# A change to a kernel

A Trainium2 kernel in raw Bass. Each change is traced through the code before it is run; then its result is given, and at the end why.

## The inputs

From the reference program:

~~~python
D_MODEL = 1024
BATCH = 1
SEQ = 512
DEPTH = 2
GRID_W = 64
CTX_LEN = 256
EPS = 1e-6
F_MIN = 1e-6
A_HEAD_DIM = 128
A_HEADS = D_MODEL // (2 * A_HEAD_DIM)
A_WIDTH = A_HEADS * A_HEAD_DIM
HGRN_CHUNK = 64
B_GROUPS = 4
B_WIDTH = D_MODEL - A_WIDTH
B_GROUP_DIM = B_WIDTH // B_GROUPS
B_CHUNK = 128
EV_IN = 5 * A_WIDTH + 2 * B_WIDTH
C_WIDTH = D_MODEL // 4
C_GROUPS = 4
C_GROUP_DIM = C_WIDTH // C_GROUPS
MLA_V_DIM = 128
MLA_HEADS = (D_MODEL - C_WIDTH) // MLA_V_DIM
MLA_NOPE = 128
MLA_ROPE = 64
MLA_QK = MLA_NOPE + MLA_ROPE
Q_LORA = 384
KV_LORA = 256
OD_IN = C_WIDTH + Q_LORA + KV_LORA + MLA_ROPE
ROPE_THETA = 10000.0
ATTN_BLOCK = 128
D_FF = 2816
CONV_W = 3
DEPTH_2 = 1
DN_HEADS = 8
DN_DK = 128
DN_DV = 128
DN_QK_WIDTH = DN_HEADS * DN_DK
DN_WIDTH = DN_HEADS * DN_DV
CONV_K = 4
CHUNK = 64
DIL_CONFIGS = ((128, 1), (512, 4), (2048, 16))
HEADS_PER_GROUP = 4
ATTN_HEADS = HEADS_PER_GROUP * len(DIL_CONFIGS)
ATTN_HEAD_DIM = 64
N_IN = sum(IN_SPLITS)
def setup_inputs(seed=0):
    out = dict(first_inputs(seed))
    for name, value in second_inputs(seed + 1).items():
        if name != "x":
            out[name + "_2"] = value
    return out
def setup_inputs(seed=0):
    import zlib
    import numpy as np
    out = dict(_drawn_inputs(seed))
    spreads = {}
    factors = {'ctx': 6.292,
     'norm_mix_w': 7.522,
     'norm_ffn_w': 6.319,
     'ev_onorm_w': 8.0,
     'ev_vnorm_w': 8.0,
     'ev_bs': 3.466,
     'od_qa_norm_w': 8.0,
     'od_w_qb': 2.769,
     'od_kva_norm_w': 8.0,
     'od_q_norm_w': 8.0,
     'od_k_norm_w': 8.0,
     'ffn_conv_b': 8.0,
     'norm_w_2': 7.359,
     'ada_b_2': 8.0,
     'a_log_2': 2.986,
     'dn_norm_w_2': 8.0,
     'final_norm_w_2': 2.781}
    for name, (base, spread) in spreads.items():
        noise = np.random.default_rng([zlib.crc32(name.encode()), seed]).standard_normal(out[name].shape)
        drawn = base * np.exp(spread * noise) if base else spread * noise
        out[name] = jnp.asarray(drawn.astype(out[name].dtype))
    for name, factor in factors.items():
        out[name] = (out[name] * factor).astype(out[name].dtype)
    return out
~~~

## The kernel

This version passes the check below. Parts that the changes do not touch are left out, as marked.

~~~python
import concourse.bass as bass
from concourse import mybir
from contextlib import ExitStack
F32 = mybir.dt.float32
F32R = mybir.dt.float32r
ALU = mybir.AluOpType
ACT = mybir.ActivationFunctionType
AX = mybir.AxisListType
P = 128
D = 1024
DT = D // P
CTX = 256
# ... lines 13 to 39 left out
    def keep_busy(self, out, n):
        for _ in range(n):
            self.nc.tensor.matmul(out, self.ident[:, :], self.ident[:, :], start=True, stop=True)
    def signals(self, stage, names):
        new = [self.nc.alloc_semaphore(f"{stage}_{n}") for n in names.split()]
        self.current = self.current + new
        return new
# ... lines 47 to 53 left out
def even(n, a, b):
    return [a + (k + 0.5) * (b - a) / n for k in range(n)]
def merged(*times):
    turns = [(at, t) for t, own in enumerate(times) for at in own]
    return [t for _, t in sorted(turns)]
def weave(order, *programs):
    for t in order:
        next(programs[t], None)
    for program_ in programs:
        for _ in program_:
            pass
class Side:
    def __init__(self, K, c, name, w_t, w_first, first, n, rows, scratch, bias, mod, buffers=None):
        nc = self.nc = K.nc
        self.w_t, self.w_first, self.first, self.n = w_t, w_first, first, n
        self.rows, self.scratch, self.bias, self.mod = rows, scratch, bias, mod
        self.vecs = rows.shape[1]
        self.raw, self.sum = buffers if buffers is not None else (
            c.enter_context(nc.sbuf_tensor(f"{name}_side_raw", [P, 2, D], F32)),
            c.enter_context(nc.sbuf_tensor(f"{name}_side_sum", [P, 2, self.vecs], F32)))
        loaded0, loaded1, self.summed, self.biased = K.signals(
            name, "side_loaded0 side_loaded1 side_summed side_biased")
        self.loaded = [loaded0, loaded1]
# ... lines 77 to 104 left out
        self.K, self.hi, self.lo, self.x, self.segs, self.scales, self.waits = K, hi, lo, x, segs, scales, waits
        self.first = []
        at = 0
        for a, b, scale, shift in segs:
# ... lines 109 to 117 left out
        pair, last = self.PAIR, self.first[-1]
# ... lines 119 to 122 left out
        order = [seg[3] for seg in self.segs] if len(self.segs) > 1 else [self.segs[0][3]] * 2
# ... lines 124 to 126 left out
        for wait in self.waits:
            dve.wait_ge(*wait)
        for out, weight, scale in self.scales:
            nc.vector.tensor_scalar(out, scale, 1.0, None, ALU.add).then_inc(self.one_more, 1)
        for n, (out, weight, scale) in enumerate(self.scales):
# ... lines 132 to 143 left out
        for first, (a, b, scale, shift) in zip(self.first, self.segs):
# ... lines 145 to 155 left out
        for first, (a, b, scale, shift) in zip(self.first, self.segs):
# ... lines 157 to 161 left out
    def __init__(self, K, c, name, w, n, kt, rhs_hi, rhs_lo, t0, T, on_act, on_dve, nxt, extra="", side=None,
                 rms_of=None, acc=None, after=None, split_turn=1, parts=1, then=1, ready=None, scaled=None,
                 makes=None, square=None, rms_ps=None):
        nc = K.nc
        self.K, self.name, self.w, self.n, self.kt, self.T, self.t0 = K, name, w, n, kt, T, t0
        self.nxt, self.side, self.rms_of, self.after, self.parts = nxt, side, rms_of, after, parts
# ... lines 168 to 192 left out
        self.slots = (n + 1) * kt
# ... lines 194 to 196 left out
        K.split_ahead = self.then
# ... lines 198 to 235 left out
        K, n = self.K, self.n
# ... lines 237 to 242 left out
        for _ in range(self.slots):
            yield
    def act(self, act):
        K, nc = self.K, self.K.nc
        def split(i):
            if i >= self.n + self.then:
                return
            g, width = self.tile(i)
            act.wait_ge(K.w_loaded[g % 2], 16 * (g // 2 + 1))
            for wait in self.matmuls_done(i - 2):
                act.wait_ge(*wait)
            nc.scalar.activation(K.whi[:, g % 2, 0:width], K.raw[:, g % 2, 0:width], ACT.Copy).then_inc(K.hi_done, 1)
# ... lines 255 to 281 left out
        K, nc = self.K, self.K.nc
        def split(i):
            if i >= self.n + self.then:
                return
            g, width = self.tile(i)
            dve.wait_ge(K.hi_done, g + 1)
            for wait in self.matmuls_done(i - 2):
                dve.wait_ge(*wait)
            nc.vector.tensor_tensor(K.wlo[:, g % 2, 0:width], K.raw[:, g % 2, 0:width],
                                    K.whi[:, g % 2, 0:width].bitcast(F32), ALU.subtract).then_inc(K.lo_done, 1)
# ... lines 292 to 318 left out
        K, nc = self.K, self.K.nc
# ... lines 320 to 375 left out
def product(K, name, w, n, kt, rhs_hi, rhs_lo, t0, T, on_act, on_dve, nxt, extra="", side=None, rms_of=None,
            busy=0):
# ... lines 378 to 400 left out
def copy_out(K, dst, func, others=()):
# ... lines 402 to 414 left out
def model_norm(K, name, x, t0, T, mods, hi=None, lo=None, plain=None, work=None,
               rows=None, given=True):
# ... lines 417 to 424 left out
        squared, total, logged, rooted, scaled, hi_done, rows_in = K.signals(
            name, "squared total logged rooted scaled hi_done rows_in")
# ... lines 427 to 493 left out
        last = g.K.nc.scalar.activation(dst[:, a:b], dst[:, a:b], ACT.Identity, bias=g.K.shift[:, i % 2, v:v + 1])
    last.then_inc(signal, 1)
def times_roots(g, dve, dst, i):
    K, nc = g.K, g.K.nc
# ... lines 498 to 513 left out
        self.K, self.T, self.conv_w, self.conv_b = K, T, conv_w, conv_b
# ... lines 515 to 613 left out
    def act(self, act):
        act.wait_ge(self.up, 1)
        self.nc.scalar.activation(self.lb[:, 1, :], self.lb[:, 0, :], ACT.Exp).then_inc(self.e_done, 1)
    def dve_first(self, dve):
        self.nc.vector.tensor_tensor(self.lb[:, 0, :], self.lb_cols, self.lb_cols, ALU.subtract).then_inc(self.up, 1)
    def dve(self, dve):
        nc, lb = self.nc, self.lb
        dve.wait_ge(self.e_done, 1)
        nc.vector.reciprocal(lb[:, 2, :], lb[:, 1, :]).then_inc(self.p_inv, 1)
        dve.wait_ge(self.p_inv, 1)
        nc.vector.tensor_tensor(lb[:, 2, :], lb[:, 1, :], lb[:, 2, :], ALU.mult).then_inc(self.p_done, 1)
        dve.wait_ge(self.p_done, 1)
        nc.vector.tensor_tensor(lb[:, 3, :], lb[:, 2, :], lb[:, 2, :], ALU.subtract).then_inc(self.lb_done, 1)
        dve.wait_ge(self.lb_done, 1)
        nc.vector.tensor_scalar(lb[:, 4, :], lb[:, 3, :], -1.0, 1.0, ALU.mult, ALU.add).then_inc(self.ready, 1)
# ... lines 629 to 633 left out
        self.K, self.A, self.x, self.cols, self.mod, self.scale = K, A, x, cols, mod, scale
# ... lines 635 to 637 left out
        G = self.GROUPS
# ... lines 639 to 646 left out
        K.split_ahead = 2
    def sp(self, sp):
        K, A = self.K, self.A
# ... lines 650 to 667 left out
        K, nc, x = self.K, self.nc, self.x
# ... lines 669 to 680 left out
        def split(g):
            act.wait_ge(K.w_loaded[g], 16)
            nc.scalar.activation(K.whi[:, g, 0:D], K.raw[:, g, 0:D], ACT.Copy).then_inc(K.hi_done, 1)
# ... lines 684 to 699 left out
        nc.scalar.activation(rstd, rstd, ACT.Exp, scale=-0.5).then_inc(self.rooted, 1)
# ... lines 701 to 711 left out
        K, nc, x, mod = self.K, self.nc, self.x, self.mod
# ... lines 713 to 747 left out
        def split(g):
            dve.wait_ge(K.hi_done, g + 1)
            nc.vector.tensor_tensor(K.wlo[:, g, 0:D], K.raw[:, g, 0:D], K.whi[:, g, 0:D].bitcast(F32),
                                    ALU.subtract).then_inc(K.lo_done, 1)
# ... lines 752 to 762 left out
        K, nc = self.K, self.nc
# ... lines 764 to 808 left out
    H = A_HEADS
# ... lines 810 to 818 left out
        scaled, floored, turned, v_back = K.signals("pj", "scaled floored turned v_back")
# ... lines 820 to 840 left out
        flow = Flow(K, c, "qvz", w, 4 * H, DT, h_hi, h_lo, 0, TOK, [(0, take)], [(1, forget)], nxt, side=side,
                    acc=acc, ready=[[(start.lo_done, k + 1)] for k in range(DT)])
# ... lines 843 to 864 left out
        order = merged(even(flow.slots, 0, flow.slots),
                       even(2 * n_chunks, (2 * H + 1) * DT, (4 * H - 1) * DT))
# ... lines 867 to 891 left out
        self.K, self.q, self.v, self.z, self.masks_in = K, q, v, z, masks_in
        H = A_HEADS
        self.NL = NL = len(JOINED)
        self.W = W = H * CHUNK
        self.steps, self.first = TOK // CHUNK, CTX // CHUNK
# ... lines 897 to 903 left out
        self.k, self.S, self.state = ([taken(f"{n}{d}", 1, work)[:, 0, :] for d in range(2)]
                                      for n in ("k", "S", "state"))
        self.kt = taken("kt", 1, work)[:, 0, :]
        self.eb_end = [c.enter_context(nc.sbuf_tensor(f"gl_eb_end{d}", [P, H], F32)) for d in range(2)]
        bank = [c.enter_context(nc.psum_tensor(f"gl_bank{m}", [P, 512], F32)) for m in range(4)]
# ... lines 909 to 950 left out
        nc, H, NL, W = self.nc, A_HEADS, self.NL, self.W
# ... lines 952 to 962 left out
        def sums(n):
            d = n % 2
            dve.wait_ge(self.logged, n + 1)
            for h in range(H):
                order = slice(None, None, -1) if d else slice(None)
                b = self.of_z(n)[:, h, order]
                last = nc.vector.tensor_tensor_scan(b, self.K.ones[:, :], b, 0.0, ALU.mult, ALU.add)
            last.then_inc(self.summed, 1)
# ... lines 971 to 1059 left out
        nc, NL = self.nc, self.NL
# ... lines 1061 to 1090 left out
        nc, H, NL = self.nc, A_HEADS, self.NL
# ... lines 1092 to 1151 left out
    TURNS = 12
    def __init__(self, K, c, ws_in, bs_in, weights, out, work, taken):
        nc = self.nc = K.nc
        self.K, self.out, self.weights, self.ws_in, self.bs_in = K, out, weights, ws_in, bs_in
# ... lines 1156 to 1180 left out
        at, _, width = f.banks[part]
# ... lines 1182 to 1196 left out
        nc, K, H = self.nc, self.K, self.HALF
# ... lines 1198 to 1225 left out
        nc, K, H = self.nc, self.K, self.HALF
# ... lines 1227 to 1267 left out
    def dve(self, dve):
        nc, H = self.nc, self.HALF
        for g in range(B_GROUPS):
            for _ in range(6):
                yield
            dve.wait_ge(self.rooted, g + 1)
            nc.vector.scalar_tensor_tensor(out=self.gb[g % 2], in0=self.gb[g % 2], scalar=self.weights[:, g:g + 1],
                                           in1=self.roots, op0=ALU.mult, op1=ALU.mult).then_inc(self.normed, 1)
            for _ in range(6):
                yield
def recurrence_and_mix(K, A, h_hi, h_lo, q, v, z, y_mlp, weights, x, nxt):
    nc = K.nc
    with ExitStack() as c:
# ... lines 1281 to 1293 left out
        flow = Flow(K, c, "uv", A["ev_uv"], 2 * B_GROUPS, DT, h_hi, h_lo, 0, TOK,
                    [(0, cm.gelus)], [(2, cm.gate)],
                    nxt, acc=[c.enter_context(nc.psum_tensor(f"uv_acc{j}", [P, 512], F32)) for j in range(3)], parts=2)
# ... lines 1297 to 1301 left out
        order = merged(flow_times, gl.times(0, 8, 14.3), mix_times)
# ... lines 1303 to 1318 left out
    TURNS = 8
    def __init__(self, K, c, o, g, weights, y_mlp, hi, lo):
        nc = self.nc = K.nc
        self.K, self.o, self.g, self.weights, self.y_mlp, self.hi, self.lo = K, o, g, weights, y_mlp, hi, lo
# ... lines 1323 to 1328 left out
        nc, H, o = self.nc, A_HEADS, self.o
# ... lines 1330 to 1349 left out
        nc, H, o = self.nc, A_HEADS, self.o
# ... lines 1351 to 1373 left out
    def pe(self, pe):
        nc, H = self.nc, A_HEADS
        for h in range(H):
            yield
            if h >= 2:
                pe.wait_ge(self.logged, h - 1)
            self.K.keep_busy(self.ps[h % 2][:, 0:P], (0, 8, 5, 3)[h])
            pe.wait_ge(self.squared, h + 1)
            for col, width in ((256, 256), (512, 512)):
                last = nc.tensor.matmul(self.ps[h % 2][:, col:col + width], self.K.ones[:, :],
                                        self.sq[:, h % 2, col - 256:col - 256 + width], start=True, stop=True)
            last.then_inc(self.total, 1)
            for _ in range(self.TURNS - 1):
                yield
def layer0(K, nc, A, x, x_back, col, cols, mods, mod0, scale1, y_hi, y_lo):
    E = Arena(nc, "st")
# ... lines 1390 to 1392 left out
    with ExitStack() as even_:
        def ev(n, shape, dt=F32, where=even_):
            return where.enter_context(nc.sbuf_tensor("ev_" + n, shape, dt))
        H = A_HEADS
# ... lines 1397 to 1449 left out
    raw, sums = E.at("side_raw", E.ROWS + 12 * D, [P, 2, D]), E.at("side_sum", E.ROWS + 20 * D, [P, 2, 2])
    K.shift = E.at("shift", E.ROWS + 20 * D + 32, [P, 2, 2])
# ... lines 1452 to 1458 left out
        rows_in, rows_done = K.signals("f0", "rows_in rows_done")
# ... lines 1460 to 1494 left out
        order = merged(*times, even(9, begin2 - 2 * t8l + 4, begin2 + 2 * t8))
# ... lines 1496 to 1544 left out
def program(nc, A, out, taps):
    with ExitStack() as ctx:
        K = Core(nc, ctx)
        K.ident = K.keep("ident", [P, P])
        K.ones = K.keep("ones", [P, P])
        K.ones64 = K.keep("ones64", [P, P])
        K.eps = K.keep("eps", [P, 1])
# ... lines 1552 to 1563 left out
        E = Arena(nc, "mid")
# ... lines 1565 to 1705 left out
    def act(self, act):
        nc, NT = self.nc, self.NT
        for m in range(2 * NT):
            yield
            act.wait_ge(self.by_channel, m + 1)
            nc.scalar.activation(self.chan[:, m, :], self.ps_c[:, 0:2 * P],
                                 ACT.Copy).then_inc(self.taken, 1)
        for f in range(2):
            for _ in range(NT):
                yield
            act.wait_ge(self.done, f + 1)
            nc.scalar.activation(self.hi[:, f, :], self.ps_y[:, :], ACT.Copy).then_inc(self.hi_done, 1)
        yield
        yield
    def dve(self, dve):
        for _ in range(3 * self.NT):
            yield
        for f in range(2):
            dve.wait_ge(self.hi_done, f + 1)
            self.nc.vector.tensor_tensor(self.lo[:, f, :], self.ps_y[:, :], self.hi[:, f, :].bitcast(F32),
                                         ALU.subtract).then_inc(self.lo_done, 1)
            for _ in range(self.NT if f == 0 else 2):
                yield
# ... lines 1729 to 1742 left out
    def pe(self, pe):
        pe.wait_ge(self.loaded, 32)
        for i, (tile, waits) in enumerate(self.jobs):
            for wait in waits:
                pe.wait_ge(*wait)
            if i:
                pe.wait_ge(self.by_sin, i)
            self.nc.tensor.matmul(self.ps[:, :], self.sw[:, :], tile, start=True, stop=True).then_inc(self.swapped, 1)
            for _ in range(self.TURNS):
                yield
    def dve(self, dve):
        nc = self.nc
        for i, (tile, waits) in enumerate(self.jobs):
            yield
            if i:
                dve.wait_ge(self.done, i)
            dve.wait_ge(self.swapped, i + 1)
            nc.vector.tensor_tensor(self.other[:, :], self.ps[:, :], self.tab[:, 1, :], ALU.mult).then_inc(self.by_sin, 1)
            nc.vector.tensor_tensor(tile, tile, self.tab[:, 0, :], ALU.mult).then_inc(self.by_cos, 1)
            yield
            dve.wait_ge(self.by_sin, i + 1)
            dve.wait_ge(self.by_cos, i + 1)
            nc.vector.tensor_tensor(tile, tile, self.other[:, :], ALU.add).then_inc(self.done, 1)
            yield
# ... lines 1767 to 1804 left out
class LatentAttention:
# ... lines 1806 to 1812 left out
        def sb(n, shape):
            return c.enter_context(nc.sbuf_tensor("la_" + n, shape, F32))
# ... lines 1815 to 1862 left out
    def dve(self, dve):
# ... lines 1864 to 1880 left out
        def lower(h):
# ... lines 1882 to 1919 left out
def layer1(K, nc, A, x, col, mods, scale2, od, y_hi, y_lo):
    with ExitStack() as odd:
        def sb(n, shape, dt=F32, where=odd):
            return where.enter_context(nc.sbuf_tensor("od_s_" + n, shape, dt))
# ... lines 1924 to 1933 left out
        with ExitStack() as c:
# ... lines 1935 to 1940 left out
            def keys(act, f, i, part):
# ... lines 1942 to 2012 left out
def late(K, nc, A, x, col, mods, scale2, mod2, y_hi, y_lo):
    E = Arena(nc, "late")
    pairs, rows = E.at("pairs", 0, [P, 3, LAT]), E.at("rows", 12 * LAT, [P, 1, D])
    raw, scratch = E.at("side_raw", 12 * LAT + 4 * D, [P, 2, D]), E.at("scratch", 12 * LAT + 12 * D, [P, D])
    sums = E.at("side_sum", 12 * LAT + 16 * D, [P, 2, 1])
# ... lines 2018 to 2023 left out
    with ExitStack() as c:
# ... lines 2025 to 2028 left out
        rows_in, rows_done = K.signals("f1", "rows_in rows_done")
# ... lines 2030 to 2066 left out
def layout1(np, I, A, blocks):
# ... lines 2068 to 2080 left out
    A["dft_c"] = np.concatenate([np.kron(np.eye(2), np.cos(a)), np.kron(np.eye(2), np.sin(a))],
                                axis=1).astype(np.float32)
# ... lines 2083 to 2096 left out
DN_HEADS = 8
NG = 2
GH = DN_HEADS // NG
DN_SCALE = float(P) ** -0.5
class NormPieces:
# ... lines 2102 to 2107 left out
    def act(self, act):
        for k in range(DT):
            act.wait_ge(self.scaled, k + 1)
            self.nc.scalar.activation(self.hi[:, k, :], self.work[:, k, :], ACT.Identity,
                                      bias=self.shift[:, k:k + 1]).then_inc(self.hi_done, 1)
    def dve(self, dve):
        nc = self.nc
        def lower(k):
# ... lines 2116 to 2129 left out
class Projections:
    def __init__(self, K, c, w, h_hi, h_lo, ab, dst, taps_w, a_log, dt_bias, by_token, nxt, ready):
# ... lines 2132 to 2134 left out
        def sb(n, shape):
            return c.enter_context(nc.sbuf_tensor("dq_" + n, shape, F32))
# ... lines 2137 to 2153 left out
    def take(self, act, f, i):
# ... lines 2155 to 2293 left out
def delta_projections(K, norm, w, h_hi, h_lo, ab, dst, taps_w, a_log, dt_bias, by_token, nxt):
    with ExitStack() as c:
        p = Projections(K, c, w, h_hi, h_lo, ab, dst, taps_w, a_log, dt_bias, by_token, nxt, norm.waits())
# ... lines 2297 to 2317 left out
class Fills:
    def __init__(self, full, empty, per_turn, emptied_per_turn=None):
        self.full, self.empty = full, empty
        self.per_turn, self.emptied = per_turn, emptied_per_turn or per_turn
    def wait_full(self, eng, turn, k):
        eng.wait_ge(self.full, turn * self.per_turn + k)
    def wait_empty(self, eng, turn, k):
        eng.wait_ge(self.empty, turn * self.emptied + k)
JOINS = (2, 4, 8, 16, 32, 64, 128)
def delta_rule(K, qkv, by_token, consts, join_masks, spare, cst, make_flow):
    nc = K.nc
    H, W, NL = DN_HEADS, GH * P, len(JOINS)
    TURNS = LAT // CHUNK
# ... lines 2331 to 2337 stand in the diff
        low, attn, grow, lowt, part, X, XT, kend, state = S
# ... lines 2339 to 2361 stand in the diff
            return colv.unsqueeze(2).to_broadcast([P, GH, P])
        def over_heads(m):
            return m.unsqueeze(1).to_broadcast([P, GH, P])
        def src(part_, G, s):
            return qkv[:, part_ * H + G * GH:part_ * H + (G + 1) * GH, s * CHUNK:(s + 1) * CHUNK]
        def one(part_, G, s, h):
            return qkv[:, part_ * H + G * GH + h, s * CHUNK:(s + 1) * CHUNK]
        def decay(G, s):
            return by_token[:, s, G * GH:(G + 1) * GH]
        def beta(G, s):
            return by_token[:, s, H + G * GH:H + (G + 1) * GH]
        def hc(h):
            return slice(h * P, (h + 1) * P)
        def in_order(begin, product_in, change, finish):
            def half(G, s, between):
                for n in range(1, NL):
                    product_in(G, s, n)
                    yield
                    for piece, o, so in between[2 * n - 2:2 * n - 1]:
                        piece(o, so)
                    yield
                    change(G, s, n)
# ... lines 2384 to 2407 stand in the diff
                sp.dma_start(cst, consts).then_inc(loaded, 16)
                sp.dma_start(joins[:, :, :], join_masks).then_inc(loaded, 16)
# ... lines 2410 to 2425 stand in the diff
                    nc.scalar.activation(attn[G][:, :], bank[G][1][:, :], ACT.Exp).then_inc(B[G].empty, 1)
                    Dk[G].wait_full(act, s, 1)
                    nc.scalar.activation(grow[G][:, :], bank[G][3][:, :], ACT.Exp).then_inc(Dk[G].empty, 1)
                def lower(G, s):
                    C[G].wait_full(act, s, 2)
# ... lines 2431 to 2447 stand in the diff
                    nc.vector.memset(state[G][:, :], 0.0).then_inc(turn_done[G], 1)
                dve.wait_ge(loaded, 32)
                def columns(G, s):
                    dve.wait_ge(turn_done[G], s + 1)
# ... lines 2452 to 2466 stand in the diff
                    C[G].wait_full(dve, s, 1)
                    nc.vector.tensor_tensor(low[G][:, :], low[G][:, :], bank[G][2][:, :],
                                            ALU.mult).then_inc(C[G].empty, 1)
                    C[G].wait_empty(dve, s, 1)
                    nc.vector.tensor_tensor(v3(low[G][:, :]), v3(low[G][:, :]), per_head(beta(G, s)),
                                            ALU.mult).then_inc(low2[G], 1)
                def queries(G, s):
                    dve.wait_ge(mask_q[G], s + 1)
                    Dk[G].wait_full(dve, s, 2)
                    nc.vector.tensor_tensor(attn[G][:, :], attn[G][:, :], bank[G][3][:, :],
                                            ALU.mult).then_inc(Dk[G].empty, 1)
                    Dk[G].wait_empty(dve, s, 1)
# ... lines 2479 to 2489 stand in the diff
                    nc.vector.tensor_tensor(src(2, G, s), v3(bank[G][3][:, :]), per_head(beta(G, s)),
                                            ALU.mult).then_inc(Dk[G].empty, 1)
# ... lines 2492 to 2521 stand in the diff
                    if n == 1:
                        dve.wait_ge(xt_first[G], s + 1)
                    else:
# ... lines 2525 to 2530 stand in the diff
                                            ALU.mult).then_inc(C[G].empty, 1)
# ... lines 2532 to 2546 stand in the diff
                    last.then_inc(then, 1)
                def turn_over(out, t, then):
# ... lines 2549 to 2561 stand in the diff
                    each_head(bank[G][1], lambda h: g_after[G][:, h, :], lambda h: upto, B[G].full)
                    if G == 1 and s == 0:
# ... lines 2564 to 2570 stand in the diff
                    each_head(bank[G][3], lambda h: one(1, G, s, h), lambda h: one(0, G, s, h), Dk[G].full)
                def lower(G, s):
                    pe.wait_ge(low2[G], s + 1)
                    C[G].wait_empty(pe, s, 1)
                    turn_over(bank[G][2], lambda h: low[G][:, hc(h)], C[G].full)
                def keys(G, s):
                    Dk[G].wait_empty(pe, s, 2)
                    turn_over(bank[G][3], lambda h: one(1, G, s, h), Dk[G].full)
# ... lines 2579 to 2617 stand in the diff
                    elif s < TURNS - 1:
                        Dk[0].wait_empty(pe, s + 1, 4)
                    else:
                        pe.wait_ge(turn_done[0], TURNS + 1)
                    for h in range(GH):
                        nc.tensor.matmul(bank[G][2][:, hc(h)], state[G][:, hc(h)], grow[G][:, hc(h)], start=True,
                                         stop=False)
                        last = nc.tensor.matmul(bank[G][2][:, hc(h)], one(2, G, s, h), attn[G][:, hc(h)],
# ... lines 2626 to 2633 stand in the diff
        nc = self.nc = K.nc
        self.K, self.g, self.qkv, self.mask, self.o, self.lse = K, g, qkv, mask, out, lse
        self.NB = NB = LAT // P
        self.WB = 2 * P if g == 0 else P
        self.WS = WS = NB * self.WB
        self.slots = 2 * self.TURNS
        def sb(n, shape):
            return c.enter_context(nc.sbuf_tensor(f"da{g}_{n}", shape, F32))
        self.msk = sb("msk", [P, WS])
        self.qs, self.ks, self.vs, self.vt = (sb(n, [P, LAT]) for n in ("qs", "ks", "vs", "vt"))
        self.p, self.pt = sb("p", [P, 2, WS]), sb("pt", [P, 2, WS])
# ... lines 2645 to 2756 left out
    def pe(self, pe):
        nc, K, g, NB, WB = self.nc, self.K, self.g, self.NB, self.WB
        ident = K.ident[:, :]
        def block_of(t, b):
            return t[:, b * P:(b + 1) * P]
        for u in range(2):
# ... lines 2763 to 2771 left out
            for b in range(NB):
                first = b if g else max(b - 1, 0)
# ... lines 2774 to 2808 left out
            for b in range(NB):
                for r in range(2):
                    last = nc.tensor.matmul(self.ps_l[64 * r:64 * r + 64, b * P:(b + 1) * P], self.lrow[:, r, b, :],
                                            ident, start=True, stop=True)
# ... lines 2813 to 2900 left out
class NormedReadout:
# ... lines 2902 to 2912 left out
    def sums(self, i):
        return self.ps[:, (i % 6) * LAT:(i % 6 + 1) * LAT]
# ... lines 2915 to 2958 left out
    def dve(self, dve):
# ... lines 2960 to 2973 left out
        def lower(m):
# ... lines 2975 to 2989 left out
def second(K, nc, A, out, x, col, mods, scale1):
    with ExitStack() as body:
        def sb(n, shape, dt=F32, where=body):
            return where.enter_context(nc.sbuf_tensor("s2_" + n, shape, dt))
        E = Arena(nc, "s2")
# ... lines 2995 to 3005 left out
        with ExitStack() as dn:
            by_token = sb("by_token", [P, LAT // CHUNK, 2 * DN_HEADS], F32, dn)
# ... lines 3008 to 3039 left out
        with ExitStack() as at:
# ... lines 3041 to 3050 left out
            sig = sb("sig", [P, 2, LAT], F32, at)
# ... lines 3052 to 3077 left out
            def lower(dve, g, i):
# ... lines 3079 to 3082 left out
            with ExitStack() as c:
# ... lines 3084 to 3091 left out
                g3 = Flow(K, c, "pgb", A["gate_b"], DT, DT, h_hi, h_lo, 0, LAT, [(0, sigmoid), (2, upper)],
                          [(0, gate_b), (2, lower)], (A["w_out2"], DT), "used summed_up in_upper in_lower", acc=acc,
                          after=g2, then=2)
# ... lines 3095 to 3126 left out
def layout2(np, I, A, blocks):
# ... lines 3128 to 3136 left out
    for g in range(3):
        A[f"da{g}"] = blocks(at[:, 0:3, g].reshape(D, 768))
    A["da_z"] = blocks(at[:, 3].reshape(D, 768))
    A["gate_a"] = blocks(w[:, 7184:8208])
    A["gate_b"] = blocks(w[:, 8208:9232])
    A["proj_a"] = blocks(I["w_proj_a_2"][0])
    A["proj_b"] = blocks(I["w_proj_b_2"][0])
    A["w_out2"] = blocks(I["w_out_2"][0])
# ... lines 3145 to 3151 stand in the diff
    none = np.full((P, P), off)
    A["da_mask0"] = np.concatenate([m for b in range(4) for m in ((before if b else none), own)],
                                   axis=1).astype(np.float32)
    cls = np.where((r >= t) & (r % 4 == t % 4), 0, off)
    A["da_mask12"] = np.stack([np.tile(own, 4), np.tile(cls, 4)]).astype(np.float32)
def layout0(np, A):
    qg, vz = A["ev_qg"], A["ev_vz"]
    half = A_HEADS * P
# ... lines 3160 to 3259 left out
~~~

## The check

Each version is built for the chip and then run in the instruction-level simulator with its race detector on. The run must end, and the outputs must be finite and agree with the reference within bounds. A version can fail by a data race, a semaphore race, a deadlock, NaN or inf, wrong values, a read of memory that it has not written, or a refusal by the build. The simulator fills memory that was never written with NaN and refuses most reads of bytes that still belong to an earlier tile. The race detector takes semaphore waits and drains, with what follows from them, as order. Queue order serves between TensorE's matmuls and transposes, except in the row-tile case below; on another engine it does not order a compute instruction's write after an earlier compute instruction's read, whatever the distance. It also counts as data races, when nothing orders them, two engines on one PSUM bank and 32-partition quadrant, reads included; two matmuls from different row tiles of one tiling mode into one bank and quadrant; and two Pool instructions in which different Q7 cores both read or both write the same 16 partitions, the cores being counted from each operand's start partition. A wait on an engine's compute instruction covers its earlier compute instructions. Most reads of SBUF or PSUM bytes last written under another tensor's name are refused, padding included.

## Change 1, to the kernel above

~~~diff
--- before.py
+++ after.py
@@ -2331,7 +2331,7 @@
     with ExitStack() as c:
         def sb(n, shape):
             return c.enter_context(nc.sbuf_tensor("dr_" + n, shape, F32))
-        joins = sb("joins", [P, NL + 1, P])
+        joins = sb("joins", [P, NL, P])
         upto, after, upto_scaled = cst[:, 0, :], cst[:, 1, :], cst[:, 2, :]
         S = [[sb(f"{n}{G}", [P, W]) for G in range(NG)] for n in
              ("low", "attn", "grow", "lowt", "part", "x", "xt", "kend", "state")]
@@ -2339,23 +2339,25 @@
         XL = low
         g_rows = [spare[:, 0:GH, G * P:(G + 1) * P] for G in range(NG)]
         g_after = [spare[:, GH:2 * GH, G * P:(G + 1) * P] for G in range(NG)]
-        ecol = [sb(f"ecol{G}", [P, 3, GH]) for G in range(NG)]
-        bcol = [sb(f"bcol{G}", [P, GH]) for G in range(NG)]
+        ecol = sb("ecol", [P, 3, TURNS, H])
+        bcol = sb("bcol", [P, TURNS, H])
         shared = c.enter_context(nc.psum_tensor("dr_bank3", [P, 512], F32))
         bank = [[c.enter_context(nc.psum_tensor(f"dr_bank{n}{G}", [P, 512], F32)) for n in range(3)] + [shared]
                 for G in range(NG)]
         flow = make_flow(c, [c.enter_context(nc.psum_tensor("dr_acc", [P, LAT], F32))])
-        each = ("turn_done rows_in after_in bcol_done low1 low2 low3 xt1 x_first xt_first "
-                "part_done mask_q kb_done qd_done fullA emptyA fullB emptyB fullC emptyC fullD emptyD").split()
-        made = K.signals("dr", "loaded " + " ".join(f"{n}{G}" for G in range(NG) for n in each))
-        loaded = made[0]
-        sig = [made[1 + G * len(each):1 + (G + 1) * len(each)] for G in range(NG)]
-        (turn_done, rows_in, after_in, bcol_done, low1, low2, low3, xt1, x_first,
-         xt_first, part_done, mask_q, kb_done, qd_done) = [[sig[G][m] for G in range(NG)] for m in range(14)]
-        A = [Fills(sig[G][14], sig[G][15], NL + 2) for G in range(NG)]
-        B = [Fills(sig[G][16], sig[G][17], NL) for G in range(NG)]
-        C = [Fills(sig[G][18], sig[G][19], NL + 2) for G in range(NG)]
-        Dk = [Fills(sig[G][20], sig[G][21], 5, 4) for G in range(NG)]
+        each = ("turn_done rows_in after_in low1 low2 xt1 xt_first x_turned "
+                "part_done mask_q qd_done fullA emptyA fullB emptyB fullC emptyC fullD emptyD").split()
+        made = K.signals("dr", "loaded sums_done ecol_done bcol_done " +
+                         " ".join(f"{n}{G}" for G in range(NG) for n in each))
+        loaded, sums_done, ecol_done, bcol_done = made[0:4]
+        sig = [made[4 + G * len(each):4 + (G + 1) * len(each)] for G in range(NG)]
+        (turn_done, rows_in, after_in, low1, low2, xt1, xt_first, x_turned,
+         part_done, mask_q, qd_done) = [[sig[G][m] for G in range(NG)] for m in range(11)]
+        A = [Fills(sig[G][11], sig[G][12], NL + 1) for G in range(NG)]
+        B = [Fills(sig[G][13], sig[G][14], 3) for G in range(NG)]
+        C = [Fills(sig[G][15], sig[G][16], NL + 2) for G in range(NG)]
+        Dk = [Fills(sig[G][17], sig[G][18], 5, 4) for G in range(NG)]
+        TURNED = 5
         def v3(t):
             return t.rearrange("p (h t) -> p h t", h=GH)
         def per_head(colv):
@@ -2384,24 +2386,29 @@
                     yield
                     for piece, o, so in between[2 * n - 1:2 * n]:
                         piece(o, so)
-                    yield
+                    yield "changed"
             def ended(G, s):
                 return [(piece, G, s) for piece in finish]
             def begun(G, s):
                 return [(piece, G, s) for piece in begin]
             for piece in begin:
                 piece(0, 0)
-                yield
+                yield "begun"
             for s in range(TURNS):
                 yield from half(0, s, ([] if s == 0 else ended(1, s - 1)) + begun(1, s))
                 yield from half(1, s, ended(0, s) + ([] if s == TURNS - 1 else begun(0, s + 1)))
             for piece in finish:
                 piece(1, TURNS - 1)
-                yield
+                yield "finished"
         def nothing(G, s):
             pass
-        turns = sum(1 for _ in in_order([nothing] * 8, lambda G, s, n: None, lambda G, s, n: None, [nothing] * 3))
-        order = merged(even(turns, 0, turns), even(flow.slots, 0, turns))
+        turns = list(in_order([nothing] * 8, lambda G, s, n: None, lambda G, s, n: None, [nothing] * 2))
+        changed = [t for t, what in enumerate(turns) if what == "changed"]
+        first, last = 10, 8 + flow.kt
+        spread = flow.slots - first - last
+        slots = (even(first, -2, 8) + [changed[m * len(changed) // spread] + 0.9 for m in range(spread)]
+                 + even(last, len(turns) - 2.2, len(turns)))
+        order = merged(even(len(turns), 0, len(turns)), slots)
         with K.block() as block:
             @block.sync
             def _(sp):
@@ -2410,16 +2417,17 @@
                 weave([], flow.sp(sp))
             @block.scalar
             def _(act):
-                act.wait_ge(loaded, 32)
+                def all_decays(G, s):
+                    act.wait_ge(sums_done, 1)
+                    nc.scalar.activation(ecol[:, :, :, :].rearrange("p a s h -> p (a s h)"),
+                                         bank[0][0][:, 0:3 * TURNS * H], ACT.Exp).then_inc(ecol_done, 1)
                 def copies(G, s):
                     act.wait_ge(turn_done[G], s + 1)
                     nc.scalar.activation(g_rows[G], per_head(decay(G, s)), ACT.Copy).then_inc(rows_in[G], 1)
-                def column_decays(G, s):
+                    if G == 0 and s == 0:
+                        all_decays(G, s)
+                def decays_low(G, s):
                     A[G].wait_full(act, s, 1)
-                    nc.scalar.activation(ecol[G][:, :, :], bank[G][0][:, 0:3 * GH].rearrange("p (a h) -> p a h", a=3),
-                                         ACT.Exp).then_inc(A[G].empty, 1)
-                def decays_low(G, s):
-                    A[G].wait_full(act, s, 2)
                     nc.scalar.activation(low[G][:, :], bank[G][0][:, :], ACT.Exp).then_inc(A[G].empty, 1)
                 def decays(G, s):
                     B[G].wait_full(act, s, 1)
@@ -2431,17 +2439,12 @@
                     nc.scalar.activation(lowt[G][:, :], bank[G][2][:, :], ACT.Copy).then_inc(C[G].empty, 1)
                 def product_in(G, s, n):
                     A[G].wait_full(act, s, 2 + n)
-                    if n == 1:
-                        act.wait_ge(x_first[G], s + 1)
                     nc.scalar.activation(XL[G][:, :], bank[G][0][:, :], ACT.Copy).then_inc(A[G].empty, 1)
-                def w_out(G, s):
-                    A[G].wait_full(act, s, NL + 2)
-                    nc.scalar.activation(src(1, G, s), v3(bank[G][0][:, :]), ACT.Copy, scale=-1.0).then_inc(A[G].empty, 1)
                 def values_out(G, s):
-                    B[G].wait_full(act, s, NL)
+                    B[G].wait_full(act, s, 3)
                     nc.scalar.activation(src(2, G, s), v3(bank[G][1][:, :]), ACT.Copy).then_inc(B[G].empty, 1)
-                weave(order, in_order([copies, column_decays, decays, decays_low, lower, nothing, nothing, nothing],
-                                      product_in, lambda G, s, n: None, [w_out, values_out, nothing]), flow.act(act))
+                weave(order, in_order([copies, nothing, decays, decays_low, lower, nothing, nothing, nothing],
+                                      product_in, lambda G, s, n: None, [values_out, nothing]), flow.act(act))
             @block.vector
             def _(dve):
                 for G in range(NG):
@@ -2452,15 +2455,17 @@
                     nc.vector.tensor_tensor(g_after[G], over_heads(after), per_head(decay(G, s)),
                                             ALU.mult).then_inc(after_in[G], 1)
                 def beta_decayed(G, s):
-                    A[G].wait_empty(dve, s, 1)
-                    nc.vector.tensor_tensor(bcol[G][:, :], beta(G, s), ecol[G][:, 0, :],
-                                            ALU.mult).then_inc(bcol_done[G], 1)
+                    if G == 0 and s == 0:
+                        dve.wait_ge(ecol_done, 1)
+                        nc.vector.scalar_tensor_tensor(out=bcol[:, :, :], in0=by_token[:, :, H:2 * H], scalar=-1.0,
+                                                       in1=ecol[:, 0, :, :], op0=ALU.mult,
+                                                       op1=ALU.mult).then_inc(bcol_done, 1)
                 def mask_attn(G, s):
                     B[G].wait_empty(dve, s, 1)
                     nc.vector.tensor_tensor(v3(attn[G][:, :]), v3(attn[G][:, :]), over_heads(upto_scaled),
                                             ALU.mult).then_inc(mask_q[G], 1)
                 def mask_low(G, s):
-                    A[G].wait_empty(dve, s, 2)
+                    A[G].wait_empty(dve, s, 1)
                     nc.vector.tensor_tensor(v3(low[G][:, :]), v3(low[G][:, :]), over_heads(after),
                                             ALU.mult).then_inc(low1[G], 1)
                     dve.wait_ge(low1[G], s + 1)
@@ -2479,11 +2484,9 @@
                     nc.vector.scalar_tensor_tensor(out=v3(grow[G][:, :]), in0=src(0, G, s), scalar=DN_SCALE,
                                                    in1=v3(grow[G][:, :]), op0=ALU.mult, op1=ALU.mult).then_inc(qd_done[G], 1)
                 def keys(G, s):
-                    dve.wait_ge(bcol_done[G], s + 1)
                     Dk[G].wait_full(dve, s, 3)
-                    nc.vector.tensor_tensor(src(1, G, s), v3(bank[G][3][:, :]), per_head(bcol[G][:, :]),
-                                            ALU.mult).then_inc(kb_done[G], 1)
-                    nc.vector.tensor_tensor(v3(kend[G][:, :]), v3(bank[G][3][:, :]), per_head(ecol[G][:, 1, :]),
+                    nc.vector.tensor_tensor(v3(kend[G][:, :]), v3(bank[G][3][:, :]),
+                                            per_head(ecol[:, 1, s, G * GH:(G + 1) * GH]),
                                             ALU.mult).then_inc(Dk[G].empty, 1)
                 def values(G, s):
                     Dk[G].wait_full(dve, s, 4)
@@ -2492,30 +2495,34 @@
                 def part_of(G, n):
                     nc.vector.tensor_tensor(v3(part[G][:, :]), v3(lowt[G][:, :]), over_heads(joins[:, n, :]),
                                             ALU.mult).then_inc(part_done[G], 1)
+                def turned(G):
+                    nc.vector.transpose(X[G][:, :], XT[G][:, :]).then_inc(x_turned[G], 1)
                 def single_tokens(G, s):
-                    dve.wait_ge(low2[G], s + 1)
-                    nc.vector.tensor_tensor(v3(X[G][:, :]), v3(low[G][:, :]), over_heads(joins[:, NL, :]),
-                                            ALU.mult).then_inc(low3[G], 1)
                     C[G].wait_empty(dve, s, 2)
                     nc.vector.tensor_tensor(v3(XT[G][:, :]), v3(lowt[G][:, :]), over_heads(joins[:, 0, :]),
                                             ALU.mult).then_inc(xt1[G], 1)
                     part_of(G, 1)
-                    dve.wait_ge(low3[G], s + 1)
-                    nc.vector.tensor_tensor(v3(X[G][:, :]), over_heads(K.ident[:, :]), v3(X[G][:, :]),
-                                            ALU.subtract).then_inc(x_first[G], 1)
                     dve.wait_ge(xt1[G], s + 1)
                     nc.vector.tensor_tensor(v3(XT[G][:, :]), over_heads(K.ident[:, :]), v3(XT[G][:, :]),
                                             ALU.subtract).then_inc(xt_first[G], 1)
+                    dve.wait_ge(xt_first[G], s + 1)
+                    turned(G)
+                    if G == 0 and s == 0:
+                        dve.wait_ge(bcol_done, 1)
+                    A[G].wait_full(dve, s, 2)
+                    Dk[G].wait_empty(dve, s, 4)
+                    for h in range(GH):
+                        last = nc.vector.scalar_tensor_tensor(
+                            out=one(2, G, s, h), in0=bank[G][0][:, hc(h)],
+                            scalar=bcol[:, s, G * GH + h:G * GH + h + 1], in1=one(2, G, s, h), op0=ALU.mult, op1=ALU.add)
+                    last.then_inc(A[G].empty, 1)
                 def change(G, s, n):
                     if n < NL - 1:
                         A[G].wait_full(dve, s, 2 + n)
                         part_of(G, n + 1)
-                        B[G].wait_full(dve, s, n + 1)
-                        C[G].wait_full(dve, s, n + 2)
-                        if n == 1:
-                            dve.wait_ge(x_first[G], s + 1)
-                        else:
-                            B[G].wait_empty(dve, s, n)
+                    if n == TURNED:
+                        dve.wait_ge(x_turned[G], (s + 1) * TURNED)
+                        B[G].wait_full(dve, s, 2)
                         nc.vector.tensor_tensor(X[G][:, :], X[G][:, :], bank[G][1][:, :],
                                                 ALU.subtract).then_inc(B[G].empty, 1)
                     C[G].wait_full(dve, s, n + 2)
@@ -2525,6 +2532,9 @@
                         C[G].wait_empty(dve, s, n + 1)
                     nc.vector.tensor_tensor(XT[G][:, :], XT[G][:, :], bank[G][2][:, :],
                                             ALU.subtract).then_inc(C[G].empty, 1)
+                    if n < TURNED:
+                        C[G].wait_empty(dve, s, n + 2)
+                        turned(G)
                 def take(G, s):
                     C[G].wait_full(dve, s, NL + 2)
                     nc.vector.tensor_scalar(src(0, G, s), v3(bank[G][2][:, :]), 1.0, None,
@@ -2532,15 +2542,14 @@
                     Dk[G].wait_full(dve, s, 5)
                     for h in range(GH):
                         last = nc.vector.scalar_tensor_tensor(
-                            out=state[G][:, hc(h)], in0=state[G][:, hc(h)], scalar=ecol[G][:, 2, h:h + 1],
+                            out=state[G][:, hc(h)], in0=state[G][:, hc(h)],
+                            scalar=ecol[:, 2, s, G * GH + h:G * GH + h + 1],
                             in1=bank[G][3][:, hc(h)], op0=ALU.mult, op1=ALU.add)
                     last.then_inc(turn_done[G], 1)
                 weave(order, in_order([columns, beta_decayed, mask_attn, mask_low, queries, keys, values, single_tokens],
-                                      lambda G, s, n: None, change, [nothing, nothing, take]), flow.dve(dve))
+                                      lambda G, s, n: None, change, [nothing, take]), flow.dve(dve))
             @block.tensor
             def _(pe):
-                K.keep_busy(bank[1][2][:, 0:P], 10)
-                pe.wait_ge(loaded, 32)
                 def each_head(out, lhsT, rhs, then):
                     for h in range(GH):
                         last = nc.tensor.matmul(out[:, hc(h)], lhsT(h), rhs(h), start=True, stop=True)
@@ -2549,13 +2558,17 @@
                     for h in range(GH):
                         last = nc.tensor.transpose(out[:, hc(h)], t(h), K.ident[:, :])
                     last.then_inc(then, 1)
-                def sums(G, s):
+                def all_sums():
+                    pe.wait_ge(loaded, 32)
+                    for m, left in enumerate((upto, after, K.ones[:, :])):
+                        last = nc.tensor.matmul(bank[0][0][:, m * TURNS * H:(m + 1) * TURNS * H], left,
+                                                by_token[:, :, 0:H], start=True, stop=True)
+                    last.then_inc(sums_done, 1)
+                def key_products(G, s):
                     pe.wait_ge(turn_done[G], s + 1)
-                    for m, left in enumerate((upto, after, K.ones[:, :])):
-                        last = nc.tensor.matmul(bank[G][0][:, m * GH:(m + 1) * GH], left, decay(G, s),
-                                                start=True, stop=True)
-                    last.then_inc(A[G].full, 1)
                     each_head(bank[G][2], lambda h: one(1, G, s, h), lambda h: one(1, G, s, h), C[G].full)
+                    if G == 0 and s == 0:
+                        all_sums()
                 def decays(G, s):
                     pe.wait_ge(rows_in[G], s + 1)
                     pe.wait_ge(after_in[G], s + 1)
@@ -2564,7 +2577,8 @@
                         Dk[0].wait_empty(pe, 0, 4)
                     each_head(bank[G][3], lambda h: g_rows[G][:, h, :], lambda h: upto, Dk[G].full)
                 def decays_low(G, s):
-                    A[G].wait_empty(pe, s, 1)
+                    if G == 0 and s == 0:
+                        pe.wait_ge(ecol_done, 1)
                     each_head(bank[G][0], lambda h: upto, lambda h: g_after[G][:, h, :], A[G].full)
                 def queries(G, s):
                     Dk[G].wait_empty(pe, s, 1)
@@ -2579,39 +2593,31 @@
                 def values(G, s):
                     Dk[G].wait_empty(pe, s, 3)
                     turn_over(bank[G][3], lambda h: one(2, G, s, h), Dk[G].full)
+                def old_state(G, s):
+                    A[G].wait_empty(pe, s, 1)
+                    each_head(bank[G][0], lambda h: one(1, G, s, h), lambda h: state[G][:, hc(h)], A[G].full)
                 def product_in(G, s, n):
                     pe.wait_ge(part_done[G], (NL - 1) * s + n)
-                    if n == 1:
-                        pe.wait_ge(x_first[G], s + 1)
-                        pe.wait_ge(xt_first[G], s + 1)
+                    if n <= TURNED:
+                        pe.wait_ge(x_turned[G], TURNED * s + n)
                     else:
-                        B[G].wait_empty(pe, s, n)
-                        C[G].wait_empty(pe, s, n + 1)
+                        B[G].wait_empty(pe, s, 2)
                     A[G].wait_empty(pe, s, n + 1)
                     each_head(bank[G][0], lambda h: part[G][:, hc(h)], lambda h: X[G][:, hc(h)], A[G].full)
                 def change(G, s, n):
                     A[G].wait_empty(pe, s, n + 2)
-                    if n == 1:
+                    C[G].wait_empty(pe, s, n + 1)
+                    if n == TURNED:
                         B[G].wait_empty(pe, s, 1)
-                        C[G].wait_empty(pe, s, 2)
-                    if n < NL - 1:
                         each_head(bank[G][1], lambda h: XT[G][:, hc(h)], lambda h: XL[G][:, hc(h)], B[G].full)
                     each_head(bank[G][2], lambda h: XL[G][:, hc(h)], lambda h: XT[G][:, hc(h)], C[G].full)
-                def w(G, s):
+                def new_values(G, s):
                     C[G].wait_empty(pe, s, NL + 1)
-                    pe.wait_ge(kb_done[G], s + 1)
-                    each_head(bank[G][0], lambda h: one(1, G, s, h), lambda h: XT[G][:, hc(h)], A[G].full)
-                def new_values(G, s):
-                    A[G].wait_empty(pe, s, NL + 2)
-                    Dk[G].wait_empty(pe, s, 4)
-                    for h in range(GH):
-                        nc.tensor.matmul(bank[G][1][:, hc(h)], XT[G][:, hc(h)], one(2, G, s, h), start=True,
-                                         stop=False)
-                        last = nc.tensor.matmul(bank[G][1][:, hc(h)], one(1, G, s, h), state[G][:, hc(h)],
-                                                start=False, stop=True)
-                    last.then_inc(B[G].full, 1)
+                    B[G].wait_empty(pe, s, 2)
+                    A[G].wait_empty(pe, s, 2)
+                    each_head(bank[G][1], lambda h: XT[G][:, hc(h)], lambda h: one(2, G, s, h), B[G].full)
                 def read_out(G, s):
-                    B[G].wait_empty(pe, s, NL)
+                    B[G].wait_empty(pe, s, 3)
                     pe.wait_ge(qd_done[G], s + 1)
                     if G == 0:
                         Dk[1].wait_empty(pe, s, 4)
@@ -2626,8 +2632,8 @@
                                                 start=False, stop=True)
                     last.then_inc(C[G].full, 1)
                     each_head(bank[G][3], lambda h: kend[G][:, hc(h)], lambda h: one(2, G, s, h), Dk[G].full)
-                weave(order, in_order([sums, decays, decays_low, queries, lower, keys, values, nothing], product_in,
-                                      change, [w, new_values, read_out]), flow.pe(pe))
+                weave(order, in_order([key_products, decays, decays_low, queries, lower, keys, values, old_state], product_in,
+                                      change, [new_values, read_out]), flow.pe(pe))
 class Dilated:
     TURNS = 10
     def __init__(self, K, c, g, qkv, mask, out, lse):
@@ -3145,7 +3151,7 @@
     r, t = np.arange(P)[:, None], np.arange(P)[None, :]
     A["dr_consts"] = np.stack([r <= t, r > t, (r <= t) * DN_SCALE], axis=1).astype(np.float32)
     joins = [(r // n == t // n) & (r % n < n // 2) & (t % n >= n // 2) for n in JOINS]
-    A["dr_joins"] = np.stack(joins + [joins[0].T], axis=1).astype(np.float32)
+    A["dr_joins"] = np.stack(joins, axis=1).astype(np.float32)
     off = np.float32(-1e30)
     own = np.where(r >= t, 0, off)
     before = np.where(t >= r, 0, off)
~~~

### Trace

1. The diff, in order:
- `joins` loses a plane.
- `ecol` becomes [P,3,TURNS,H] and `bcol` [P,TURNS,H], one buffer each instead of one per G.
- The semaphore list is rebuilt: A has NL+1 fills per turn, B has 3, C has NL+2, Dk has 5/4. `TURNED = 5`.
- `finish` shrinks to two pieces, and flow slots are placed by `changed`.
- ACT loses its `loaded` wait, `column_decays`, the `x_first` wait and `w_out`, and gains `all_decays`.
- DVE builds `bcol` once, `keys` no longer overwrites `src(1)`, X comes from `nc.vector.transpose`, and `single_tokens` updates `one(2)`.
- PE gains `all_sums` and `old_state`; `w` goes; X products on bank 1 remain only at n = 5.
- `dr_joins` drops its transposed plane.

2. Semaphore indices. `each` holds 11 plain names, then fullA at 11, B at 13, C at 15, Dk at 17; `made[4 + ...]` follows four shared names. All agree. The DMA into `joins` and its source both have 7 planes.

3. Fill counts, NL = 7 and n = 1..6.
- A: `decays_low` 1, `old_state` 2, `product_in` 3..8 = NL+1. Empties: ACT 1, DVE `single_tokens` 2, ACT 3..8.
- B: `decays` 1, `change` at n = 5 is 2, `new_values` 3, emptied by ACT, DVE, ACT.
- C: `key_products` 1, `lower` 2, `change` 3..8, `read_out` 9.
- Each wait index matches: `new_values` waits C empty 8, B empty 2, A empty 2. `read_out` waits B empty 3.
- x_turned: one in `single_tokens`, four for n = 1..4, five per turn. `product_in` waits 5s+n and DVE at n = 5 waits 5(s+1). Consistent.

4. Does a 32x32-block transpose give X? The Trainium skill's VectorE page says DVE transposes 32x32 blocks independently, not a full 128x128. Transposes run when the joined block size is 2, 4, 8, 16 and 32. At those sizes XT is nonzero only inside the diagonal 32-blocks: identity minus masked `lowt`, then products of such matrices. All other entries are exact zeros, so blockwise equals full per head, and 512 columns split evenly into heads. At n = 5 (size 64) X is updated by the bank 1 product instead, and `product_in(6)` reads it after `B[G].wait_empty(pe, s, 2)`. After n = 6 X is unused. The values hold.

5. Races on X and XT. `turned` reads XT and the next `change` writes XT on the same engine; is that write after read ordered? `change` n waits C full n+2, made by PE after `product_in` n, which waited x_turned 5s+n, the very transpose in question (n = 1: the first; n = 5: the fifth). Closed for n ≤ 5, and n = 6 follows no new transpose. `turned` writes X after PE read it in `product_in` n: the C full n+2 wait covers that earlier matmul. `turned` reads XT after `C[G].wait_empty(dve, s, n + 2)` on its own write. In the next turn, `xt1` overwrites XT after `take` waited C full 9, later on PE than `new_values`. The first transpose waits `xt_first`.

6. Dropped `x_first` wait before ACT writes XL = low: DVE no longer reads `low` in `single_tokens`. The remaining reader is PE `lower`, earlier than A full 3, and PE had waited low2. For n > 1, A full 2+n follows PE's earlier XL reads. Closed.

7. `all_sums`: three matmuls write columns m*32..m*32+31 of `bank[0][0]` with TURNS = 4, H = 8, 96 columns in all; each starts and ends its own group, so bit clearing does no harm. The rhs `by_token[:, :, 0:H]` has 32 elements per partition in (s, h) order, matching `(a s h)` in the Exp. The output is 2-D and the rhs 3-D; the element counts agree, and whether the builder wants equal ranks is not printed. PE waits `loaded` 32 first; `key_products` before it needs only qkv and `turn_done`. ACT waits `sums_done`, DVE and PE `decays_low(0,0)` wait `ecol_done`. ACT reads neither `cst` nor `joins`, so its lost `loaded` wait guards nothing visible.

8. ecol and bcol readers. `keys`, `take` and `bcol` all follow DVE's `ecol_done` wait at piece 1 of (0,0). The scalar read of `bcol` follows `dve.wait_ge(bcol_done, 1)`. Indices `G * GH + h` stay under 8.

9. Algebra. Formerly the new values were XT^T·(beta v) plus the negated W times state. Now `one(2)` = beta v − beta·exp(sum)·(K^T state), then XT^T applied. Equivalent, because bcol carries the −1.0. `src(1)` remains the channel-major key, which `old_state` needs as lhsT, and nothing overwrites it. State for turn s is ready: `key_products` waited turn_done s+1.

10. `one(2)` writes: PE transposed it before Dk full 4; DVE's write in `values` is waited through `Dk[G].wait_empty(dve, s, 4)`; the in-place update increments A empty 2, which `new_values` awaits; ACT overwrites after B full 3. The operands are one PSUM tensor and one SBUF tensor, legal for VectorE.

11. Bank reuse. `decays_low` lost its per-turn wait: in turn s-1 PE `change(6)` already waited A empty 8. `decays` on bank 1 follows `read_out`'s B empty 3. Shared bank 3 keeps its sequence: `read_out(0,s)` waits Dk[1] empty 4, `read_out(1,s)` waits Dk[0] of turn s+1 (in the last turn `turn_done[0]` TURNS + 1), and each next `decays` follows a `turn_done` wait.

12. Deadlock. Half (0,s) carries 2+8 pieces in 12 places; `single_tokens` at place 9 meets PE `old_state` at the same place, which waits only A empty 1. PE `product_in` n = 1 comes a half later. ACT, DVE and PE share one `order`; `changed` has 48 entries and index `m * 48 // spread` stays in range. Flow's own left-out lines keep the same order on every engine.

13. Space: `joins` shrinks 512 bytes; the new columns take 512 against 128 before. No growth.

14. Weighing: no fault was met. The riskiest access is the transpose of XT beside its rewrite in the following `change`; `pe.wait_ge(x_turned[G], TURNED * s + n)` followed by C full closes it. What remains open is the builder's view of the 3-D matmul operand and of the transpose. A pass is forecast.

Verdict before the run: it passes the check (chance of passing: 84 in 100).

### Result

The version passed the check. It also gave the right result on a Trainium2 chip.

## Why change 1 passed

A near version failed with a data race:

~~~text
RaceCondition: Single-core race (core 0)
WRITE(dr_xt0) without proper synchronization with prior op READ(dr_xt0) which is PE instruction #10360, but this WRITE is only synchronized with PE instructions through #10359.
Prior Instruction I-19721 :  PE Matmult wait:S[dr_emptyB0]>=1 out=[dt.float32@dr_bank10_set:[[512, 128], [1, 128]]] in=[dt.float32@dr_low0_set:[[512, 128], [1, 128]], dt.float32@dr_xt0_set:[[512, 128], [1, 128]]] start_tensor_calc=True stop_tensor_calc=True tile_size=(128, 128) tile_position=(0, 0) 
[cut]
~~~

From that version to this one:

~~~diff
--- before.py
+++ after.py
@@ -2521,4 +2521,9 @@
                         A[G].wait_full(dve, s, 2 + n)
                         part_of(G, n + 1)
+                    if n == TURNED:
+                        dve.wait_ge(x_turned[G], (s + 1) * TURNED)
+                        B[G].wait_full(dve, s, 2)
+                        nc.vector.tensor_tensor(X[G][:, :], X[G][:, :], bank[G][1][:, :],
+                                                ALU.subtract).then_inc(B[G].empty, 1)
                     C[G].wait_full(dve, s, n + 2)
                     if n == 1:
@@ -2531,9 +2536,4 @@
                         C[G].wait_empty(dve, s, n + 2)
                         turned(G)
-                    elif n == TURNED:
-                        dve.wait_ge(x_turned[G], (s + 1) * TURNED)
-                        B[G].wait_full(dve, s, 2)
-                        nc.vector.tensor_tensor(X[G][:, :], X[G][:, :], bank[G][1][:, :],
-                                                ALU.subtract).then_inc(B[G].empty, 1)
                 def take(G, s):
                     C[G].wait_full(dve, s, NL + 2)
@@ -2608,8 +2608,8 @@
                     A[G].wait_empty(pe, s, n + 2)
                     C[G].wait_empty(pe, s, n + 1)
-                    each_head(bank[G][2], lambda h: XL[G][:, hc(h)], lambda h: XT[G][:, hc(h)], C[G].full)
                     if n == TURNED:
                         B[G].wait_empty(pe, s, 1)
                         each_head(bank[G][1], lambda h: XT[G][:, hc(h)], lambda h: XL[G][:, hc(h)], B[G].full)
+                    each_head(bank[G][2], lambda h: XL[G][:, hc(h)], lambda h: XT[G][:, hc(h)], C[G].full)
                 def new_values(G, s):
                     C[G].wait_empty(pe, s, NL + 1)
~~~

The easiest place to break was `XT` at n = 5 (`TURNED`). There PE reads it twice: as lhsT of the bank 1 product, `lambda h: XT[G][:, hc(h)], lambda h: XL[G][:, hc(h)], B[G].full`, and as rhs of the bank 2 product that raises `C[G].full`. DVE then subtracts into `XT`.

The deciding rule is the check's: a wait on an engine's compute instruction covers that engine's earlier compute instructions, not later ones. In the near version the bank 2 product stood first. DVE's `C[G].wait_full(dve, s, n + 2)` therefore left the bank 1 product uncovered, and its B full wait came only after the `XT` write.

The message matches. PE is covered through #10359, likely the last bank 2 matmul. #10360 reads `dr_xt0`, writes `dr_bank10` and waits `dr_emptyB0>=1`, which is `B[G].wait_empty(pe, s, 1)` at G = 0, s = 0. The write is not named; it is likely the DVE subtract into `XT` at n = 5.

The passing version closes this twice. PE issues the bank 1 product before the one that raises C full, and DVE does `B[G].wait_full(dve, s, 2)` before it writes `XT`. By the rule either alone would cover the read; neither single edit was run.

The trace in hindsight. The forecast was right. Step 5 came nearest: it ordered the DVE transposes before the `XT` rewrites through x_turned and C full, which holds. It did not examine the other reader of `XT`, PE's bank 1 product at n = 5, so the risk the near version exposes was left unclosed. Step 14 accordingly named the transpose as the riskiest access. The recounts agree: five x_turned per turn, B 3, A 8, C 9, 48 `changed` entries and 512 against 128 bytes of columns. TURNS = 4 rests on left-out definitions, though `for b in range(4)` agrees. The passing build settles step 7's doubt about operand ranks and the open doubt about the transpose; the chip's right result is reported separately.

To carry over. When a change drops or moves products so that one buffer is read by two TensorE products with different completion semaphores, check that the wait before the buffer's rewrite lies on the later product or on a later compute instruction of TensorE, or that there are waits on both products, or that a drain or what follows from other waits covers both reads.
